# A change to a kernel

A Trainium2 kernel in Tile. Each change is traced through the code before it is run; then its result is given, and at the end why.

## The inputs

From the reference program:

~~~python
D_MODEL = 2048
BATCH = 1
SEQ = 256
DEPTH = 4
N_MIXERS = 3
PLE_DIM = 256
EPS = 1e-6
NEG = -1e30
BIG = 1e4
SB_HEADS = 16
SB_HEAD_DIM = D_MODEL // SB_HEADS
SB_WIDTH = SB_HEADS * SB_HEAD_DIM
SB_QBLOCK = 128
NSA_HEADS = 16
NSA_KV_GROUPS = 4
NSA_HEAD_DIM = D_MODEL // NSA_HEADS
NSA_WIDTH = NSA_HEADS * NSA_HEAD_DIM
NSA_CMP_LEN = 32
NSA_CMP_STRIDE = 16
NSA_SEL_LEN = 64
NSA_SEL_TOPK = 16
NSA_WINDOW = 512
NSA_QBLOCK = 64
NSA_N_BRANCH = 3
NSA_IN_DIM = (NSA_HEADS * NSA_HEAD_DIM + 6 * NSA_KV_GROUPS * NSA_HEAD_DIM
              + NSA_N_BRANCH * NSA_HEADS + NSA_WIDTH)
GM_GROUPS = 16
GM_CHUNK = 128
GM_WIDTH = D_MODEL
GM_GROUP_DIM = GM_WIDTH // GM_GROUPS
N_A = (DEPTH + 2) // 3
N_B = (DEPTH + 1) // 3
N_C = DEPTH // 3
kernel_name = "hybrid_sb_nsa_gmlp_decoder"
_drawn_inputs = setup_inputs
def setup_inputs(seed: int = 0) -> dict:
    key = jax.random.key(seed)
    ks = jax.random.split(key, 24)
    f32 = jnp.float32
    def normal(k, shape, scale):
        return jax.random.normal(k, shape, f32) * scale
    Dh = NSA_HEAD_DIM
    return {
        "x": normal(ks[0], (BATCH, SEQ, D_MODEL), 1.0),
        "p": normal(ks[1], (DEPTH, BATCH, SEQ, PLE_DIM), 1.0),
        "norm_g": 1.0 + normal(ks[2], (DEPTH, D_MODEL), 0.02),
        "final_norm_g": 1.0 + normal(ks[3], (D_MODEL,), 0.02),
        "ple_proj": normal(ks[4], (DEPTH, PLE_DIM, D_MODEL), PLE_DIM ** -0.5),
        "ple_gate": normal(ks[5], (DEPTH, D_MODEL, D_MODEL), D_MODEL ** -0.5),
        "sb_w_in": normal(ks[6], (N_A, D_MODEL, 4 * SB_WIDTH), D_MODEL ** -0.5),
        "sb_w_out": normal(ks[7], (N_A, SB_WIDTH, D_MODEL), SB_WIDTH ** -0.5),
        "nsa_w_in": normal(ks[8], (N_B, D_MODEL, NSA_IN_DIM), D_MODEL ** -0.5),
        "nsa_cmp_pos_k": normal(ks[9], (N_B, NSA_CMP_LEN, Dh), 0.1),
        "nsa_cmp_pos_v": normal(ks[10], (N_B, NSA_CMP_LEN, Dh), 0.1),
        "nsa_cmp_k_w1": normal(ks[11], (N_B, NSA_CMP_LEN * Dh, Dh), (NSA_CMP_LEN * Dh) ** -0.5),
        "nsa_cmp_k_w2": normal(ks[12], (N_B, Dh, Dh), Dh ** -0.5),
        "nsa_cmp_v_w1": normal(ks[13], (N_B, NSA_CMP_LEN * Dh, Dh), (NSA_CMP_LEN * Dh) ** -0.5),
        "nsa_cmp_v_w2": normal(ks[14], (N_B, Dh, Dh), Dh ** -0.5),
        "nsa_w_out": normal(ks[15], (N_B, NSA_WIDTH, D_MODEL), NSA_WIDTH ** -0.5),
        "gm_w_in": normal(ks[16], (N_C, D_MODEL, 3 * GM_WIDTH), D_MODEL ** -0.5),
        "gm_v_norm_g": 1.0 + normal(ks[17], (N_C, GM_WIDTH), 0.02),
        "gm_w_s": normal(ks[18], (N_C, GM_GROUPS, GM_CHUNK, GM_CHUNK), GM_CHUNK ** -0.5),
        "gm_b_s": 1.0 + normal(ks[19], (N_C, GM_GROUPS, GM_CHUNK), 0.1),
        "gm_w_out": normal(ks[20], (N_C, GM_WIDTH, D_MODEL), GM_WIDTH ** -0.5),
    }
def setup_inputs(seed=0):
    import zlib
    import numpy as np
    out = dict(_drawn_inputs(seed))
    spreads = {}
    factors = {'norm_g': 3.312,
     'final_norm_g': 2.936,
     'nsa_cmp_pos_k': 8.0,
     'nsa_cmp_pos_v': 3.666,
     'gm_v_norm_g': 8.0}
    for name, (base, spread) in spreads.items():
        noise = np.random.default_rng([zlib.crc32(name.encode()), seed]).standard_normal(out[name].shape)
        drawn = base * np.exp(spread * noise) if base else spread * noise
        out[name] = __import__('jax').numpy.asarray(drawn.astype(out[name].dtype))
    for name, factor in factors.items():
        out[name] = (out[name] * factor).astype(out[name].dtype)
    return out
~~~

## The kernel

This version passes the check below.

~~~python
from contextlib import ExitStack
import numpy as np
import concourse.bass as bass
import concourse.tile as tile
from concourse import mybir
from concourse._compat import with_exitstack
F32 = mybir.dt.float32
F32R = mybir.dt.float32r
AF = mybir.ActivationFunctionType
ALU = mybir.AluOpType
AX = mybir.AxisListType
P = 128
D = 2048
S = 256
KT = D // P
DEPTH = 4
EPS = 1e-6
HD = 128
H = 16
G = 4
NCMP = 15
CMP_LEN = 32
CMP_STRIDE = 16
SCALE = HD ** -0.5
BIG = 1e30
SLOPES = [float(s) for s in np.exp2(-8.0 * np.arange(1, H + 1) / H).astype(np.float32)]
LNEXP = "natural_log_exp_and_others"
EXP = "exp_and_others"
FINAL_G, VNORM_G = DEPTH, DEPTH + 1
RAW_BUFS = 3
SPLIT_AHEAD = 3
LEAD = 4
class Trunk:
    def __init__(self, ctx, tc, a, out):
        self.tc, self.nc, self.a, self.out = tc, tc.nc, a, out
        ec = ctx.enter_context
        self.const = ec(tc.tile_pool(name="const", bufs=1))
        self.wp = ec(tc.tile_pool(name="wp", bufs=1))
        self.tmp = ec(tc.tile_pool(name="tmp", bufs=2))
        self.acc = ec(tc.tile_pool(name="acc", bufs=3, space=bass.MemoryType.PSUM))
        self.pp = ec(tc.tile_pool(name="pp", bufs=1, space=bass.MemoryType.PSUM))
        ec(tc.manual_schedule())
        self.steps, self.units, self.bg, self.urgent = [], [], [], []
        self.before_load, self.before_cut, self.after_cut = {}, {}, {}
        c = self.const
        self.x = c.tile([P, KT, S], F32, name="x")
        self.act = [c.tile([P, KT, 2, S], F32R, name=f"act{i}") for i in range(2)]
        self.ssq = c.tile([P, S], F32, name="ssq")
        self.pools = []
        self.psplit = c.tile([P, 2, 2, S], F32R, name="psplit")
    def bank(self, tag):
        return self.pp.tile([P, 512], F32, tag=tag, name=f"ps_{tag}")
    def split(self, hi, lo, src, scale=None):
        nc = self.nc
        if scale is None:
            nc.scalar.activation(hi, src, AF.Copy)
            nc.vector.tensor_sub(lo, src, hi.bitcast(F32))
        else:
            nc.scalar.activation(hi, src, AF.Copy, scale=scale)
            nc.vector.scalar_tensor_tensor(lo, src, scale, hi.bitcast(F32), op0=ALU.mult,
                                           op1=ALU.subtract)
    def stacked(self, out, src, row):
        self.nc.scalar.activation(out, src, AF.Copy)
        r = slice(row, row + 32)
        self.nc.vector.tensor_sub(out[r], src[r], out[r].bitcast(F32))
    def mm3(self, out, l, r, start=False, stop=False):
        mm = self.nc.tensor.matmul
        mm(out, l[0], r[0], start=start, stop=False, skip_group_check=True)
        mm(out, l[0], r[1], start=False, stop=False, skip_group_check=True)
        mm(out, l[1], r[0], start=False, stop=stop, skip_group_check=True)
    def g_of(self, row, k):
        return self.gv[:, row * KT + k:row * KT + k + 1]
    def hook(self, f):
        self.steps.append((None, f))
    def unit(self, ap, cols, pe, split=True):
        self.steps.append((len(self.units), pe))
        self.units.append((ap, cols, split))
    def load(self):
        raw = self.wp.tile([P, 2, 1024], F32, name="raw", bufs=RAW_BUFS)
        i = self.loaded
        (a, n, _), (b, m, _) = (self.units + [(None, 0, None)])[i:i + 2]
        step = b.offset - a.offset if m and a.tensor.name == b.tensor.name else 0
        if n == m and step > 0 and i not in self.before_load:
            self.nc.sync.dma_start(raw[:, :, :n], bass.AP(tensor=a.tensor, offset=a.offset,
                                                          ap=[[n, P], [step, 2], [1, n]]))
        else:
            for j, (ap, c) in enumerate(((a, n), (b, m))):
                if i + j in self.before_load:
                    self.before_load[i + j]()
                for n, t in enumerate(self.pieces(i + j, c)):
                    if n:
                        self.load_tile(n)
                    self.nc.sync.dma_start(raw[:, j, t], ap[:, t])
        for j in range(2):
            self.raw[i + j] = raw[:, j]
        self.loaded += 2
    def pieces(self, i, cols):
        n = cols // 2 if i == 0 else cols
        return [slice(c, c + n) for c in range(0, cols, n)] if cols else []
    def cut(self):
        _, cols, split = self.units[self.n_cut]
        if self.n_cut in self.before_cut:
            self.before_cut[self.n_cut]()
        raw = self.raw.pop(self.n_cut)
        if split:
            wh = self.wp.tile([P, 1024], F32R, name="wh", bufs=SPLIT_AHEAD + 1)
            wl = self.wp.tile([P, 1024], F32R, name="wl", bufs=SPLIT_AHEAD + 1)
            for n, t in enumerate(self.pieces(self.n_cut, cols)):
                if n:
                    self.cut_tile(n)
                self.split(wh[:, t], wl[:, t], raw[:, t])
            self.ops[self.n_cut] = (wh, wl)
        else:
            self.ops[self.n_cut] = (raw, None)
        if self.n_cut in self.after_cut:
            self.after_cut[self.n_cut]()
        self.n_cut += 1
    def run(self):
        self.raw, self.ops, self.loaded, self.n_cut = {}, {}, 0, 0
        n = len(self.units)
        for i, f in self.steps:
            if i is None:
                f()
                continue
            while self.urgent:
                g = self.urgent.pop(0)
                if next(g, True) is None:
                    self.bg.append(g)
            while self.n_cut <= min(i + SPLIT_AHEAD, n - 1):
                while self.loaded <= min(self.n_cut // 2 * 2 + 2 * RAW_BUFS - 2, n - 1):
                    self.load()
                self.cut()
            self.resume()
            f(*self.ops.pop(i))
    def resume(self):
        self.bg += self.urgent
        self.urgent = []
        for g in list(self.bg):
            try:
                next(g)
            except StopIteration:
                self.bg.remove(g)
    def drain(self):
        while self.bg or self.urgent:
            self.resume()
    def fm(self, w, n, act, post):
        for u in self.fm_units(w, n, act, post):
            self.unit(*u)
    def fm_lead(self, tiles, between=None):
        us = [self.fm_units(*t, bank="A" if i == LEAD - 1 else None)
              for i, t in enumerate(tiles[:LEAD])]
        for h in range(2):
            if h == 1 and between:
                between()
            for u in us:
                self.unit(*u[h])
        for t in tiles[LEAD:]:
            self.fm(*t)
    def fm_units(self, w, n, act, post, joined=False, bank=None):
        st = {}
        def half(hf):
            def pe(wh, wl):
                mm = self.nc.tensor.matmul
                if hf == 0:
                    st["ps"] = (self.bank(bank).rearrange("p (a s) -> p a s", a=2) if bank else
                                self.acc.tile([P, 2, S], F32, name="acc"))
                ps = st["ps"]
                for j in range(8):
                    k = hf * 8 + j
                    if joined:
                        c = slice(j * P, (j + 1) * P)
                        self.mm3(ps[:, 0], (wh[:, c], wl[:, c]), (act[:, k, 0], act[:, k, 1]),
                                 start=k == 0, stop=k == KT - 1)
                        continue
                    mm(ps, wh[:, j * P:(j + 1) * P], act[:, k], start=k == 0, stop=False,
                       skip_group_check=True)
                    mm(ps[:, 0], wl[:, j * P:(j + 1) * P], act[:, k, 0], start=False,
                       stop=k == KT - 1, skip_group_check=True)
                if hf == 1:
                    self.bg.append(post(ps))
            return pe
        return [(w[n, hf], 1024, half(hf)) for hf in range(2)]
    def tm_units(self, w, nb, act, post, banks=None):
        st = {}
        def part(q):
            def pe(wh, wl):
                mm = self.nc.tensor.matmul
                if q == 0:
                    st["ps"] = [self.bank(b) for b in banks] if banks else [
                        self.acc.tile([P, 512], F32, name="acc") for _ in range(2)]
                for i in range(2):
                    ps = st["ps"][i]
                    t = slice(i * P, (i + 1) * P)
                    for j in range(2):
                        k = 2 * q + j
                        w_h, w_l = wh[:, j * 512:(j + 1) * 512], wl[:, j * 512:(j + 1) * 512]
                        mm(ps, act[:, k, 0, t], w_h, start=k == 0, stop=False)
                        mm(ps, act[:, k, 0, t], w_l, start=False, stop=False)
                        mm(ps, act[:, k, 1, t], w_h, start=False, stop=k == KT - 1)
                if q == 7:
                    self.urgent.append(post(st["ps"]))
            return pe
        return [(w[nb, q], 1024, part(q)) for q in range(8)]
    def tm(self, w, nb, act, post):
        for u in self.tm_units(w, nb, act, post):
            self.unit(*u)
    def joined(self, ps, out):
        t = self.tmp.tile([P, S], F32, name="t_lo")
        self.nc.scalar.activation(t, ps[:, 1], AF.Copy)
        self.nc.vector.tensor_add(out, ps[:, 0], t)
    def scaled(self, ps, by, out=None):
        j = self.tmp.tile([P, S], F32, name="t_join")
        self.joined(ps, j)
        out = j if out is None else out
        self.nc.vector.tensor_mul(out, j, by)
        return out
    def constants(self):
        nc, c, a = self.nc, self.const, self.a
        nc.scalar.preload_act_table_set(LNEXP)
        self.gv = c.tile([P, 6 * KT], F32, name="gv")
        nc.scalar.dma_start(self.gv, a["gvec"])
        self.ones = c.tile([P, P], F32, name="ones")
        self.ident = c.tile([P, P], F32, name="ident")
        self.tri = c.tile([P, P], F32R, name="tri")
        self.nones = c.tile([P, P], F32R, name="nones")
        t = self.tmp.tile([P, P], F32, name="tri32", bufs=1)
        nc.vector.memset(self.ones, 1.0)
        nc.vector.memset(t, -1.0)
        nc.vector.tensor_copy(self.nones, t)
        nc.gpsimd.affine_select(t, t, pattern=[[-1, P]], base=0, channel_multiplier=1,
                                compare_op=ALU.is_ge, fill=0.0)
        nc.vector.tensor_copy(self.tri, t)
        nc.gpsimd.affine_select(self.ident, self.ones, pattern=[[-1, P]], base=0,
                                channel_multiplier=1, compare_op=ALU.is_equal, fill=0.0)
    def load_tile(self, k, n=1):
        self.nc.sync.dma_start(self.x[:, k:k + n], self.a["xT"][:, k:k + n])
    def cut_tile(self, k):
        self.split(self.act[0][:, k, 0], self.act[0][:, k, 1], self.x[:, k], self.g_of(0, k))
    def load_x(self):
        nc = self.nc
        def load(q):
            return lambda: self.load_tile(2 * q, 2 if q else 1)
        def cut(q):
            def f():
                for k in range(2 * q, 2 * q + 2 if q else 1):
                    self.cut_tile(k)
            return f
        sums = self.tmp.tile([P, 4, S], F32, name="proj")[:, :2]
        def squares(q):
            def f():
                t = sums
                if q:
                    t = self.bank("AB"[q % 2]).rearrange("p (a b) -> p a b", a=2)
                nc.scalar.activation(t, self.x[:, 2 * q:2 * q + 2], AF.Square)
                if q:
                    nc.vector.tensor_add(sums, sums, t)
                if q == KT // 2 - 1:
                    nc.vector.tensor_add(self.ssq, sums[:, 0], sums[:, 1])
            return f
        for q in range(KT // 2):
            self.before_load[2 * q] = load(q)
            self.before_cut[2 * q] = cut(q)
            self.after_cut[2 * q + 1] = squares(q)
    def square(self, k):
        nc = self.nc
        if k == 0:
            nc.gpsimd.tensor_mul(self.ssq, self.x[:, k], self.x[:, k])
        else:
            sq = self.tmp.tile([P, S], F32, name="sq")
            nc.gpsimd.tensor_mul(sq, self.x[:, k], self.x[:, k])
            nc.gpsimd.tensor_add(self.ssq, self.ssq, sq)
    def rsqrt(self, out, ms, t):
        nc = self.nc
        nc.scalar.activation(t, ms, AF.Ln)
        nc.scalar.activation(out, t, AF.Exp, scale=-0.5)
        nc.vector.tensor_scalar(ms, ms, -0.5, None, op0=ALU.mult)
        nc.vector.tensor_mul(ms, ms, out)
        nc.vector.tensor_mul(ms, ms, out)
        nc.vector.scalar_tensor_tensor(out, ms, 1.5, out, op0=ALU.add, op1=ALU.mult)
    def rstd(self):
        nc = self.nc
        ps = self.bank("E")
        mm = nc.tensor.matmul
        mm(ps[:, :S], self.ones, self.ssq, start=True, stop=True)
        for i in range(2):
            mm(ps[:, S + i:S + i + 1], self.ssq[:, i * P:(i + 1) * P], self.ones[:, :1],
               start=False, stop=True, skip_group_check=True)
        w = S + 2
        ms, t, self.r = (self.tmp.tile([P, S + 2], F32, name=n, bufs=1)
                         for n in ("ms", "ms_t", "rstd"))
        nc.scalar.preload_act_table_set(LNEXP)
        nc.vector.tensor_scalar(ms, ps[:, :w], 1.0 / D, EPS, op0=ALU.mult, op1=ALU.add)
        self.rsqrt(self.r, ms, t)
        self.rb = self.r[:, :S]
        self.rq = self.tmp.tile([P, S], F32, name="rstd_q", bufs=1)
        nc.vector.tensor_scalar(self.rq, self.r[:, :S], SCALE, None, op0=ALU.mult)
    def rt(self, i):
        return self.r[:, S + i:S + i + 1]
    def begin_layer(self, layer, name):
        def f():
            self.close_pools()
            self.mid = self.open_pool(name)
            self.bg.append(gen())
        def gen():
            for _ in range(KT - 2 if layer == 0 else 3):
                yield
            self.rstd()
            p = self.tmp.tile([P, 4, S], F32, name="proj")[:, :2]
            self.nc.sync.dma_start(p, self.a["pT"][layer])
            for _ in range(2 * RAW_BUFS):
                yield
            self.split(self.psplit[:, :, 0], self.psplit[:, :, 1], p)
        self.hook(f)
    def open_pool(self, name):
        stack = ExitStack()
        self.pools.append(stack)
        return stack.enter_context(self.tc.tile_pool(name=name, bufs=1))
    def close_pools(self, keep=0):
        self.drain()
        while len(self.pools) > keep:
            self.pools.pop().close()
    def out_proj(self, w, act_in, act_out, between=None):
        nc = self.nc
        def post_of(n):
            def gen(ps):
                xk = self.x[:, n]
                nc.vector.tensor_add(xk, ps[:, 0], xk)
                nc.vector.tensor_add(xk, ps[:, 1], xk)
                yield
                self.split(act_out[:, n, 0], act_out[:, n, 1], xk)
            return gen
        self.fm_lead([(w, n, act_in, post_of(n)) for n in range(KT)], between)
    def ple(self, layer, act_in, act_out):
        nc, a = self.nc, self.a
        st = {}
        def proj(q):
            def pe(wh, wl):
                ps = [self.bank("A"), self.bank("B")]
                p = self.psplit
                for j in range(4):
                    o = ps[j // 2][:, (j % 2) * S:(j % 2 + 1) * S]
                    for k in range(2):
                        c = slice(k * 512 + j * P, k * 512 + (j + 1) * P)
                        self.mm3(o, (wh[:, c], wl[:, c]), (p[:, k, 0], p[:, k, 1]), start=k == 0,
                                 stop=k == 1)
                def gen():
                    t = self.tmp.tile([P, 4, S], F32, name="proj")
                    for j in range(2):
                        nc.scalar.activation(t[:, 2 * j:2 * j + 2],
                                             ps[j].rearrange("p (a b) -> p a b", a=2), AF.Copy)
                    st["proj"] = t
                    return
                    yield
                self.bg.append(gen())
            return pe
        def post_of(n):
            def gen(ps):
                xk = self.x[:, n]
                sg = self.tmp.tile([P, S], F32, name="sg")
                pr = st["proj"][:, n % 4]
                last = layer + 1 == DEPTH and n + 1 == KT
                if last:
                    self.last = ps, pr
                    return
                self.joined(ps, sg)
                yield
                nc.scalar.activation(sg, sg, AF.Sigmoid)
                nc.vector.tensor_mul(sg, sg, pr)
                nc.vector.tensor_add(xk, xk, sg)
                self.square(n)
                yield
                if layer + 1 < DEPTH:
                    self.split(act_out[:, n, 0], act_out[:, n, 1], xk, self.g_of(layer + 1, n))
                else:
                    nc.scalar.activation(xk, xk, AF.Copy, scale=self.g_of(FINAL_G, n))
            return gen
        def proj_unit(q):
            self.unit(a["ple_proj"][layer, q], 1024, proj(q))
        tiles = [(a["ple_gate"][layer], n, act_in, post_of(n)) for n in range(KT)]
        self.fm_lead(tiles[:3], between=lambda: proj_unit(0))
        self.fm(*tiles[3])
        for q in range(1, 4):
            proj_unit(q)
            for n in range(4 * q, 4 * q + 4):
                last = layer + 1 == DEPTH and n + 1 == KT
                for u in self.fm_units(*tiles[n], joined=last):
                    self.unit(*u)
    def last_norm(self):
        nc = self.nc
        x, m = self.x, self.mid
        xk = x[:, KT - 1]
        ps, pr = self.last
        sg, sq, msh, t, r, eps = (m.tile([P, w], F32, name=n) for n, w in (
            ("gate", S), ("sq", S), ("msh", S), ("ln", S), ("r", S), ("eps", 1)))
        nc.vector.memset(eps, EPS)
        sums, rp = self.bank("E")[:, :S], self.bank("D")
        mm = nc.tensor.matmul
        mm(sums, self.ones, self.ssq, start=True, stop=True)
        nc.scalar.activation(sg, ps[:, 0], AF.Sigmoid)
        nc.scalar.preload_act_table_set(LNEXP)
        nc.vector.tensor_mul(sg, sg, pr)
        nc.vector.tensor_add(xk, xk, sg)
        nc.vector.tensor_mul(sq, xk, xk)
        mm(sums, self.ones, sq, start=False, stop=True, skip_group_check=True)
        nc.scalar.activation(t, sums, AF.Ln, scale=1.0 / D, bias=eps)
        nc.scalar.activation(r, t, AF.Exp, scale=-0.5)
        nc.vector.tensor_scalar(msh, sums, -0.5 / D, -0.5 * EPS, op0=ALU.mult, op1=ALU.add)
        nc.scalar.activation(xk, xk, AF.Copy, scale=self.g_of(FINAL_G, KT - 1))
        nc.vector.tensor_mul(msh, msh, r)
        nc.vector.tensor_mul(msh, msh, r)
        nc.vector.scalar_tensor_tensor(rp[:, :S], msh, 1.5, r, op0=ALU.add, op1=ALU.mult)
        nc.gpsimd.tensor_scalar(t, msh, 1.5, None, op0=ALU.add)
        nc.gpsimd.tensor_mul(t, t, r)
        o = [m.tile([P, n, S], F32, name=f"o{i}") for i, n in enumerate((1, 2, 3, 2, 3, 2, 3))]
        k = 0
        for i, y in enumerate(o):
            n = y.shape[1]
            e, q, by = ((nc.vector, nc.sync, rp[:, :S]), (nc.gpsimd, nc.scalar, t))[i in (1, 5)]
            e.tensor_mul(y, x[:, k:k + n], by[:, None].to_broadcast([P, n, S]))
            q.dma_start(self.out[:, k:k + n], y)
            k += n
    def sb(self, layer, j, act_in, act_out):
        nc, a = self.nc, self.a
        w = a["sb_qkz"][j]
        st = {}
        W = S + P
        v_bufs = 2 if layer == 0 else 1
        def v_post(hg):
            def gen(ps):
                v = self.mid.tile([P, 2, 512], F32R, name="v", bufs=v_bufs)
                v1 = self.mid.tile([P, 512], F32, name="v1", bufs=v_bufs)
                self.split(v[:, 0], v[:, 1], ps[0], self.rt(0))
                nc.scalar.activation(v1, ps[1], AF.Copy, scale=self.rt(1))
                st["v", hg] = v, v1
                return
                yield
            return gen
        def qk_post(h, which):
            def gen(ps):
                n = S if which == "q" else P
                t = self.mid.tile([P, S], F32, name=which + "32", bufs=2)
                self.scaled(ps, self.rq if which == "q" else self.rb, t)
                yield
                o = self.mid.tile([P, 2, n], F32R, name=which, bufs=2)
                self.split(o[:, 0], o[:, 1], t[:, :n])
                st[which, h] = o, t
                if which == "k":
                    yield
                    yield
                    yield from attend(h)
            return gen
        def clear(t):
            d = t.rearrange("p (a b) -> p a b", b=P)[:, 0:3:2]
            nc.gpsimd.affine_select(d, d, pattern=[[0, 2], [1, P]], base=-1,
                                    channel_multiplier=-1, compare_op=ALU.is_ge, fill=0.0)
        def attend(h):
            mm = nc.tensor.matmul
            (q, q32), (k, k32) = st.pop(("q", h)), st.pop(("k", h))
            z = self.bank("AB"[h % 2])
            zf, zl, zd = z[:, :S], z[:, S:W], z[:, P:S]
            self.mm3(zf, (k[:, 0], k[:, 1]), (q[:, 0], q[:, 1]), start=True, stop=True)
            mm(zl, k32[:, P:], q32[:, P:], start=False, stop=True, skip_group_check=True)
            yield
            sp = self.mid.tile([P, W], F32, name="e32", bufs=2)
            nc.vector.tensor_scalar(sp, z[:, :W], 40.0, None, op0=ALU.min)
            nc.scalar.activation(sp, sp, AF.Exp)
            nc.scalar.activation(sp, sp, AF.Ln, bias=1.0)
            nc.vector.tensor_max(sp, z[:, :W], sp)
            clear(sp)
            yield
            s2 = self.mid.tile([P, 2, W], F32R, name="s2")
            self.split(s2[:, 0], s2[:, 1], sp)
            yield
            yield
            for b in range(2):
                mm(z[:, :W], self.tri, s2[:, b], start=False, stop=False, skip_group_check=True)
                mm(zd, self.nones, s2[:, b, S:], start=False, stop=b == 1, skip_group_check=True)
            t = self.mid.tile([P, W], F32, name="e32", bufs=2)
            al = self.mid.tile([P, 2, S], F32R, name="al")
            yield
            nc.scalar.activation(t, z[:, :W], AF.Exp)
            clear(t)
            yield
            self.split(al[:, 0], al[:, 1], t[:, :S])
            yield
            yield
            v, v1 = st["v", h // 4]
            d = slice((h % 4) * HD, (h % 4 + 1) * HD)
            o = self.bank("CD"[h % 2])
            self.mm3(o[:, :S], (v[:, 0, d], v[:, 1, d]), (al[:, 0], al[:, 1]), start=True)
            mm(o[:, P:S], v1[:, d], t[:, S:], start=False, stop=True, skip_group_check=True)
            yield
            self.head_out(st, h, o[:, :S], 2)
        self.begin_layer(layer, f"sb{j}")
        nz = 0
        for hg, n_z in enumerate((4, 4, 1, 7)):
            if layer == 0 and hg == 0:
                for us in zip(*(self.tm_units(a["sb_v"][j], i, act_in, v_post(i), b)
                                for i, b in enumerate((None, "CD")))):
                    for u in us:
                        self.unit(*u)
            elif layer or hg > 1:
                self.tm(a["sb_v"][j], hg, act_in, v_post(hg))
            for h in range(4 * hg, 4 * hg + 4):
                self.fm(w, h, act_in, qk_post(h, "q"))
                self.fm(w, KT + h, act_in, qk_post(h, "k"))
            for _ in range(n_z):
                self.fm(w, 2 * KT + nz, act_in, self.z_post(st, nz, act_out))
                nz += 1
        self.out_proj(a["sb_w_out"][j], act_out, act_in, self.gated(st, 4))
    def head_out(self, st, h, src, bufs):
        if h % 4 == 0:
            st["o", h // 4] = self.mid.tile([P, 4, S], F32, name="o", bufs=bufs)
        self.nc.scalar.activation(st["o", h // 4][:, h % 4], src, AF.Copy)
        st["done", h] = True
    def z_post(self, st, h, act_out):
        nc = self.nc
        def gen(ps):
            hg = h // 4
            if h % 4 == 0:
                st["z", hg] = self.mid.tile([P, 4, S], F32, name="zg", bufs=1)
            z = st["z", hg]
            self.scaled(ps, self.rb, z[:, h % 4])
            if h % 4 < 3:
                return
            while not all(st.get(("done", 4 * hg + i)) for i in range(4)):
                yield
            o = st["o", hg]
            nc.scalar.activation(z, z, AF.Silu)
            nc.scalar.preload_act_table_set(LNEXP)
            for i in range(0, 4, 2):
                if hg < 3:
                    yield
                k = slice(4 * hg + i, 4 * hg + i + 2)
                nc.vector.tensor_mul(o[:, i:i + 2], o[:, i:i + 2], z[:, i:i + 2])
                self.split(act_out[:, k, 0], act_out[:, k, 1], o[:, i:i + 2])
            st["gated", hg] = True
        return gen
    def gated(self, st, n):
        def f():
            while not all(st.get(("gated", i)) for i in range(n)):
                self.resume()
        return lambda: self.hook(f)
    def nsa(self, layer, act_in, act_out):
        nc, a = self.nc, self.a
        w, wt = a["nsa_fm"], a["nsa_tm"]
        mm = nc.tensor.matmul
        st = {}
        def begin():
            m = self.mid
            st["k3"] = m.tile([P, 2, 2, S], F32R, name="k3")
            st["v3"] = m.tile([P, 2, S], F32R, name="v3")
            st["v1"] = m.tile([P, 2, 512], F32, name="v1")
            st["kc"] = m.tile([P, G, NCMP], F32, name="kc")
            st["vc"] = m.tile([P, G * HD], F32R, name="vc")
            st["pc3"] = [m.tile([P, 2, 4, 32], F32, name=f"pc3{i}") for i in range(2)]
            for t in st["pc3"]:
                nc.gpsimd.memset(t, 0.0)
            st["gate"] = m.tile([P, 2, 3, H], F32, name="gate")
            st["d1"] = m.tile([P, S], F32, name="d1")
            st["dc"] = m.tile([P, 2, NCMP], F32, name="dc")
            for t, pat, base in ((st["d1"], [[1, S]], -P),
                                 (st["dc"], [[-P, 2], [CMP_STRIDE, NCMP]], CMP_LEN - 1)):
                nc.gpsimd.iota(t, pattern=pat, base=base, channel_multiplier=-1,
                               allow_small_or_imprecise_dtypes=True)
                nc.gpsimd.affine_select(t, t, pattern=[[-s, n] for s, n in pat], base=-base,
                                        channel_multiplier=1, compare_op=ALU.is_ge, fill=-BIG)
            st["d0"] = st["d1"][:, P:]
            st["valid"] = m.tile([P, 1], F32, name="valid")
            nc.gpsimd.affine_select(st["valid"], self.ones[:, :1], pattern=[[0, 1]],
                                    base=-(CMP_LEN - 1), channel_multiplier=1,
                                    compare_op=ALU.is_ge, fill=0.0)
            c = st["c"] = self.open_pool("cmp")
            st["raw"] = [c.tile([P, G, S], F32, name=f"raw{b}") for b in range(2)]
            st["pos"] = [c.tile([P, CMP_LEN], F32, name=f"pos{b}") for b in range(2)]
            st["w2"] = [c.tile([P, HD], F32, name=f"w2{b}") for b in range(2)]
            st["h3"] = c.tile([P, G, 4, 32], F32, name="h3")
            nc.gpsimd.memset(st["h3"], 0.0)
            for b, s in enumerate("kv"):
                nc.sync.dma_start(st["pos"][b], a[f"pos_{s}"])
                nc.sync.dma_start(st["w2"][b], a[f"nsa_cmp_{s}_w2"][0])
        def keys(g):
            t = 4 * g + 4
            return (act_out[:, t], act_out[:, t + 1]) if g < 3 else (st["k3"][:, 0], st["k3"][:, 1])
        def values(g):
            t = act_out[:, 4 * g + 6] if g < 3 else st["v3"]
            return t[:, 0], t[:, 1]
        def cmp_post(b, g):
            def gen(ps):
                t = st["raw"][b]
                self.scaled(ps, self.rb, t[:, g])
                if g == G - 1:
                    x = st["c"].tile([P, CMP_LEN, G, NCMP], F32, name="win")
                    st["win", b] = x
                    half = CMP_STRIDE
                    for i in range(CMP_LEN // half):
                        src = t[:, :, i * half:i * half + NCMP * half].rearrange(
                            "p g (c l) -> p l g c", l=half)
                        ps_ = st["pos"][b][:, i * half:(i + 1) * half]
                        for g2 in range(G):
                            nc.vector.tensor_add(
                                x[:, i * half:(i + 1) * half, g2], src[:, :, g2],
                                ps_[:, :, None].to_broadcast([P, half, NCMP]))
                return
                yield
            return gen
        def cmp_unit(b, q):
            def pe(raw, _):
                if q == 0:
                    st["cps", b] = self.bank("AB"[b])
                ps = st["cps", b]
                n = G * NCMP
                for j in range(8):
                    l = 8 * q + j
                    mm(ps[:, :n], raw[:, j * P:(j + 1) * P],
                       st["win", b][:, l].rearrange("p g c -> p (g c)"), start=l == 0,
                       stop=l == CMP_LEN - 1)
                if q == 3:
                    self.bg.append(cmp_gen(b, ps))
            return pe
        def cmp_gen(b, ps):
            n = G * NCMP
            if b == 0:
                h = st["c"].tile([P, n], F32, name="cmp_h")
                nc.scalar.activation(h, ps[:, :n], AF.Gelu)
            else:
                h3 = st["h3"]
                h = ps[:, :n].rearrange("p (g c) -> p g c", g=G)
                for i in range(3):
                    nc.scalar.activation(h3[:, :, i, :NCMP], h, AF.Gelu)
            nc.scalar.preload_act_table_set(EXP)
            yield
            yield
            yield
            o = self.bank("C")
            if b == 0:
                mm(o[:, :n], st["w2"][0], h, start=True, stop=True)
                nc.vector.tensor_copy(st["kc"].rearrange("p g c -> p (g c)"), o[:, :n])
            else:
                for g in range(G):
                    mm(o[:, g * HD:(g + 1) * HD], h3[:, g].rearrange("p i c -> p (i c)"),
                       st["w2"][1], start=g == 0, stop=g == G - 1, skip_group_check=True)
                self.stacked(st["vc"], o, 64)
        def k_post(b, g):
            def gen(ps):
                t = self.scaled(ps, self.rb)
                yield
                hi, lo = keys(g)
                self.split(hi[:, b], lo[:, b], t)
            return gen
        def v_post(b):
            def gen(ps):
                d = slice(b * HD, (b + 1) * HD)
                n = 3 * HD
                self.split(act_out[:, 6:KT:4, 0, d], act_out[:, 6:KT:4, 1, d],
                           ps[0][:, :n].rearrange("p (g d) -> p g d", g=3), self.rt(0))
                self.split(st["v3"][:, 0, d], st["v3"][:, 1, d], ps[0][:, n:], self.rt(0))
                nc.scalar.activation(st["v1"][:, b], ps[1], AF.Copy, scale=self.rt(1))
                return
                yield
            return gen
        def gate_unit(wh, wl):
            n = 3 * H
            ps = self.acc.tile([P, 2, S], F32, name="acc")
            for k in range(KT):
                c = slice(k * n, (k + 1) * n)
                mm(ps[:n], wh[:, c], act_in[:, k], start=k == 0, stop=False,
                   skip_group_check=True)
                mm(ps[:n, 0], wl[:, c], act_in[:, k, 0], start=False, stop=k == KT - 1,
                   skip_group_check=True)
            self.bg.append(gate_post(ps))
        def gate_post(ps):
            n = 3 * H
            t = st["c"].tile([n, S], F32, name="g_lo")
            e = st["c"].tile([n, S], F32, name="g")
            nc.scalar.activation(t, ps[:n, 1], AF.Copy)
            nc.vector.tensor_add(e, ps[:n, 0], t)
            nc.vector.tensor_mul(e, e, self.rb[:n])
            nc.scalar.activation(e, e, AF.Exp, scale=-1.0)
            nc.vector.tensor_scalar(e, e, 1.0, None, op0=ALU.add)
            yield
            yield
            ps = self.bank("D")
            for i in range(2):
                nc.tensor.transpose(ps[:, i * n:(i + 1) * n], e[:, i * P:(i + 1) * P],
                                    self.ident[:n, :n])
            g = st["gate"].rearrange("p i b h -> p (i b h)")
            nc.vector.reciprocal(g, ps[:, :2 * n])
            nc.vector.tensor_scalar(st["gate"][:, 0, 0], st["gate"][:, 0, 0], st["valid"], None,
                                    op0=ALU.mult)
        def to_heads():
            self.close_pools(keep=1)
            self.mid = self.open_pool("heads")
        def q_post(h):
            def gen(ps):
                q = self.mid.tile([P, S], F32, name="q")
                self.scaled(ps, self.rq, q)
                yield
                qs = self.mid.tile([P, 2, S], F32R, name="qs")
                self.split(qs[:, 0], qs[:, 1], q)
                yield
                yield
                yield from attend(h, q, qs)
            return gen
        def z_post(h):
            def gen(ps):
                z = self.mid.tile([P, S], F32, name="z", bufs=3)
                th = self.mid.tile([P, S], F32, name="th")
                self.scaled(ps, self.rb, z)
                yield
                nc.scalar.activation(th, z, AF.Tanh, scale=0.5)
                yield
                nc.gpsimd.tensor_mul(th, th, z)
                nc.gpsimd.tensor_add(z, z, th)
                while ("o", h) not in st:
                    yield
                o = st["o", h]
                nc.gpsimd.tensor_mul(o, o, z)
                yield
                self.split(act_out[:, h, 0], act_out[:, h, 1], o)
                st["gated", h] = True
            return gen
        def attend(h, q, qs):
            g = h // (H // G)
            m = self.mid
            sa, sb = self.bank("A"), self.bank("B")
            kh, kl = keys(g)
            self.mm3(sa.rearrange("p (b s) -> p b s", b=2), (qs[:, 0, P:], qs[:, 1, P:]), (kh, kl),
                     start=True, stop=True)
            self.mm3(sb[:, :S].rearrange("p (b s) -> p b s", b=2), (qs[:, 0, :P], qs[:, 1, :P]),
                     (kh[:, :, :P], kl[:, :, :P]), start=True)
            for i in range(2):
                mm(sb[:, S + i * NCMP:S + (i + 1) * NCMP], q[:, i * P:(i + 1) * P], st["kc"][:, g],
                   start=False, stop=i == 1, skip_group_check=True)
            p1 = m.tile([P, 2, S], F32, name="p1", bufs=2)
            p0 = m.tile([P, 2, P], F32, name="p0", bufs=2)
            pc = m.tile([P, 2, NCMP], F32, name="pc", bufs=2)
            mx = m.tile([P, 2, 3], F32, name="mx")
            sm = m.tile([P, 2, 3], F32, name="sm")
            srcs = ((p1, st["d1"][:, None].to_broadcast([P, 2, S]),
                     sa.rearrange("p (b s) -> p b s", b=2), mx[:, 1, 1:]),
                    (p0, st["d0"][:, None].to_broadcast([P, 2, P]),
                     sb[:, :S].rearrange("p (b s) -> p b s", b=2), mx[:, 0, 1:]),
                    (pc, st["dc"],
                     sb[:, S:S + 2 * NCMP].rearrange("p (b s) -> p b s", b=2), mx[:, :, 0]))
            yield
            for t, d, s, _ in srcs:
                nc.vector.scalar_tensor_tensor(t, d, SLOPES[h], s, op0=ALU.mult, op1=ALU.add)
            for t, _, _, x in srcs:
                nc.vector.tensor_reduce(x, t, op=ALU.max, axis=AX.X, negate=True)
            parts = []
            for b in range(2):
                parts.append((p1[:, b], 1, b + 1))
                parts.append((p0[:, b], 0, b + 1))
                parts.append((pc[:, b], b, 0))
            yield
            for t, i, b in parts:
                nc.scalar.activation(t, t, AF.Exp, bias=mx[:, i, b:b + 1],
                                     accum_out=sm[:, i, b:b + 1])
            yield
            nc.vector.reciprocal(sm, sm)
            nc.vector.tensor_mul(sm, sm, st["gate"][:, :, :, h])
            pc3 = st["pc3"][h % 2]
            for t, i, b in parts:
                if b == 0:
                    nc.vector.tensor_scalar(pc3[:, i, :3, :NCMP],
                                            t[:, None].to_broadcast([P, 3, NCMP]),
                                            sm[:, i, b:b + 1], None, op0=ALU.mult)
                else:
                    nc.vector.tensor_scalar(t, t, sm[:, i, b:b + 1], None, op0=ALU.mult)
            yield
            yield
            pt = m.tile([P, 2, 2, S], F32R, name="pt")
            pt1 = m.tile([P, 2, P], F32, name="pt1")
            ptc = m.tile([P, S], F32R, name="ptc")
            pss = []
            for b in range(2):
                ps = self.bank("CD"[b])
                for n, (s, o) in enumerate(((p0[:, b], slice(0, P)), (p1[:, b, :P], slice(P, S)),
                                            (p1[:, b, P:], slice(S, S + P)))):
                    nc.tensor.transpose(ps[:, o], s, self.ident)
                nc.tensor.transpose(ps[:, S + P:], pc3[:, b].rearrange("p i c -> p (i c)"),
                                    self.ident)
                pss.append(ps)
            yield
            yield
            for b, ps in enumerate(pss):
                t = slice(b * P, (b + 1) * P)
                self.stacked(ptc[:, t], ps[:, S + P:], 32)
                self.split(pt[:, 0, b], pt[:, 1, b], ps[:, :S])
                nc.scalar.activation(pt1[:, b], ps[:, S:S + P], AF.Copy)
            yield
            yield
            d = slice(g * HD, (g + 1) * HD)
            o = self.bank("E")
            vh, vl = values(g)
            mm(o[:, :S], st["vc"][:, d], ptc, start=True, stop=False, skip_group_check=True)
            for b in range(2):
                e = slice(b * HD, (b + 1) * HD)
                self.mm3(o[:, :S], (vh[:, e], vl[:, e]), (pt[:, 0, b], pt[:, 1, b]))
                mm(o[:, P:S], st["v1"][:, b, d], pt1[:, b], start=False, stop=b == 1,
                   skip_group_check=True)
            yield
            t = m.tile([P, S], F32, name="o", bufs=5)
            nc.scalar.activation(t, o[:, :S], AF.Copy, scale=0.5)
            st["o", h] = t
        def cmp_units(b):
            for q in range(4):
                self.unit(a["cmp_w1"][b, q], 1024, cmp_unit(b, q), split=False)
        self.begin_layer(layer, "nsa")
        self.hook(begin)
        def k_tile(b, g):
            self.fm(w, 24 + 4 * b + g, act_in, k_post(b, g))
        def cmp_tiles(b):
            for g in range(G):
                self.fm(w, 16 + 4 * b + g, act_in, cmp_post(b, g))
        self.tm(wt, 0, act_in, v_post(0))
        cmp_tiles(0)
        self.tm(wt, 1, act_in, v_post(1))
        cmp_units(0)
        cmp_tiles(1)
        self.unit(a["nsa_g"], KT * 3 * H, gate_unit)
        k_tile(0, 0)
        cmp_units(1)
        k_tile(1, 0)
        k_tile(0, 1)
        self.hook(to_heads)
        z = iter(range(H))
        fill = [(1, 1), (0, 2), (1, 2), None, None, (0, 3), None, None, None, (1, 3)] + [None] * 11
        for h in range(H):
            self.fm(w, h, act_in, q_post(h))
            for f in fill[h:h + 1] if h + 1 < H else fill[h:]:
                if f:
                    k_tile(*f)
                else:
                    n = next(z)
                    self.fm(w, 32 + n, act_in, z_post(n))
        self.out_proj(a["nsa_w_out"], act_out, act_in, self.gated(st, H))
    def gmlp(self, layer, act_in, act_out):
        nc, a = self.nc, self.a
        mm = nc.tensor.matmul
        st = {}
        def begin():
            m = self.mid
            st["v"] = m.tile([P, 2, D], F32, name="v")
            st["ws"] = m.tile([P, H, P], F32, name="ws")
            st["b"] = m.tile([P, H, P], F32, name="b")
            st["ss"] = m.tile([P, 2, 4], F32, name="ss")
            nc.sync.dma_start(st["ws"], a["gm_wsT"])
            b = a["gm_b_s"]
            nc.sync.dma_start(st["b"], bass.AP(tensor=b.tensor, offset=b.offset,
                                               ap=[[0, P], [P, H], [1, P]]))
            nc.gpsimd.affine_select(st["ws"], st["ws"], pattern=[[0, H], [1, P]], base=0,
                                    channel_multiplier=-1, compare_op=ALU.is_ge, fill=0.0)
        def v_post(nb):
            def gen(ps):
                for i in range(2):
                    v = st["v"][:, i, nb * 512:(nb + 1) * 512]
                    nc.scalar.activation(v, ps[i], AF.Gelu, scale=self.rt(i))
                for i in range(2):
                    v = st["v"][:, i, nb * 512:(nb + 1) * 512]
                    sq = self.mid.tile([P, 512], F32, name="vsq", bufs=1)
                    nc.scalar.activation(sq, v, AF.Square, accum_out=st["ss"][:, i, nb:nb + 1])
                if nb == 3:
                    ms = self.mid.tile([P, 2], F32, name="vms")
                    t = self.mid.tile([P, 2], F32, name="vt")
                    r = self.mid.tile([P, 2], F32, name="vr")
                    nc.vector.tensor_reduce(ms, st["ss"], op=ALU.add, axis=AX.X)
                    nc.vector.tensor_scalar(ms, ms, 1.0 / D, EPS, op0=ALU.mult, op1=ALU.add)
                    nc.scalar.preload_act_table_set(LNEXP)
                    self.rsqrt(r, ms, t)
                    for i in range(2):
                        nc.vector.tensor_scalar(st["v"][:, i], st["v"][:, i], r[:, i:i + 1], None,
                                                op0=ALU.mult)
                return
                yield
            return gen
        def u_post(n):
            def gen(ps):
                if n % 4 == 0:
                    st["u", n // 4] = self.mid.tile([P, 4, S], F32, name="u", bufs=2)
                u = st["u", n // 4][:, n % 4]
                self.scaled(ps, self.rb, u)
                yield
                nc.scalar.activation(u, u, AF.Gelu)
                yield
                yield
                o = self.bank("AB"[n % 2])
                for i in range(2):
                    mm(o[:, i * P:(i + 1) * P], st["v"][:, i, n * P:(n + 1) * P], st["ws"][:, n],
                       start=i == 0, stop=i == 1, skip_group_check=True)
                yield
                y = self.tmp.tile([P, S], F32, name="sg")
                nc.vector.scalar_tensor_tensor(
                    y.rearrange("p (i t) -> p i t", i=2),
                    o[:, :S].rearrange("p (i t) -> p i t", i=2), self.g_of(VNORM_G, n),
                    st["b"][:, n][:, None].to_broadcast([P, 2, P]), op0=ALU.mult, op1=ALU.add)
                nc.vector.tensor_mul(u, u, y)
            return gen
        def z_post(n):
            def gen(ps):
                z = self.tmp.tile([P, S], F32, name="sg")
                u = st["u", n // 4][:, n % 4]
                self.scaled(ps, self.rb, z)
                yield
                nc.scalar.activation(z, z, AF.Silu)
                nc.vector.tensor_mul(z, z, u)
                yield
                self.split(act_out[:, n, 0], act_out[:, n, 1], z)
            return gen
        self.begin_layer(layer, "gmlp")
        self.hook(begin)
        for nb in range(4):
            self.tm(a["gm_v"], nb, act_in, v_post(nb))
        for b in range(4):
            for n in range(4 * b, 4 * b + 4):
                self.fm(a["gm_uz"], n, act_in, u_post(n))
            for n in range(4 * b, 4 * b + 4):
                self.fm(a["gm_uz"], KT + n, act_in, z_post(n))
        self.out_proj(a["gm_w_out"], act_out, act_in)
    def build(self):
        self.constants()
        self.load_x()
        for layer in range(DEPTH):
            a0, a1 = self.act[layer % 2], self.act[1 - layer % 2]
            if layer % 3 == 0:
                self.sb(layer, layer // 3, a0, a1)
            elif layer % 3 == 1:
                self.nsa(layer, a0, a1)
            else:
                self.gmlp(layer, a0, a1)
            self.ple(layer, a0, a1)
        self.run()
        self.close_pools()
        self.mid = self.open_pool("end")
        self.last_norm()
        self.close_pools()
@with_exitstack
def trunk_kernel(ctx: ExitStack, tc: tile.TileContext, a, out):
    Trunk(ctx, tc, a, out).build()
def _fm(w):
    n = w.shape[1] // P
    return np.ascontiguousarray(w.reshape(2, 8, P, n, P).transpose(3, 0, 2, 1, 4)).reshape(
        n, 2, P, 1024)
def _tm(w):
    n = w.shape[1] // 512
    return np.ascontiguousarray(w.reshape(8, 2, P, n, 512).transpose(3, 0, 2, 1, 4)).reshape(
        n, 8, P, 1024)
def _col(g):
    return g.reshape(KT, P).T
def _arrays(i):
    r = {}
    r["xT"] = i["x"][0].T.reshape(KT, P, S).transpose(1, 0, 2)
    r["pT"] = i["p"][:, 0].transpose(0, 2, 1).reshape(DEPTH, 2, P, S).transpose(0, 2, 1, 3)
    r["gvec"] = np.concatenate(
        [_col(g) for g in i["norm_g"]] + [_col(i["final_norm_g"]), _col(i["gm_v_norm_g"][0])], 1)
    w = i["sb_w_in"]
    r["sb_qkz"] = np.stack([np.concatenate([_fm(x[:, :2 * D]), _fm(x[:, 3 * D:])]) for x in w])
    r["sb_v"] = np.stack([_tm(x[:, 2 * D:3 * D]) for x in w])
    r["sb_w_out"] = np.stack([_fm(x) for x in i["sb_w_out"]])
    r["ple_gate"] = np.stack([_fm(x) for x in i["ple_gate"]])
    r["ple_proj"] = i["ple_proj"].reshape(DEPTH, 2, P, 4, 512).transpose(0, 3, 2, 1, 4).reshape(
        DEPTH, 4, P, 1024)
    w = i["nsa_w_in"][0]
    o = np.cumsum([0, D, 512, 512, 512, 512, 512, 512, 3 * H, D]).tolist()
    c = [w[:, s:e] for s, e in zip(o, o[1:])]
    r["nsa_fm"] = np.concatenate([_fm(c[n]) for n in (0, 1, 2, 3, 5, 8)])
    r["nsa_tm"] = np.concatenate([_tm(c[n]) for n in (4, 6)])
    r["nsa_g"] = c[7].reshape(KT, P, 3 * H).transpose(1, 0, 2).reshape(P, KT * 3 * H)
    r["cmp_w1"] = np.stack([i[f"nsa_cmp_{s}_w1"][0].reshape(4, 8, P, HD).transpose(0, 2, 1, 3)
                            .reshape(4, P, 1024) for s in "kv"])
    for s in "kv":
        r[f"pos_{s}"] = i[f"nsa_cmp_pos_{s}"][0].T
        r[f"nsa_cmp_{s}_w2"] = i[f"nsa_cmp_{s}_w2"]
    r["nsa_w_out"] = _fm(i["nsa_w_out"][0])
    w = i["gm_w_in"][0]
    r["gm_uz"] = np.concatenate([_fm(w[:, :D]), _fm(w[:, 2 * D:])])
    r["gm_v"] = _tm(w[:, D:2 * D])
    r["gm_wsT"] = i["gm_w_s"][0].transpose(2, 0, 1)
    r["gm_b_s"] = i["gm_b_s"][0]
    r["gm_w_out"] = _fm(i["gm_w_out"][0])
    return {k: np.ascontiguousarray(v) for k, v in r.items()}
def kernel(**inputs):
    import concourse.bacc as bacc
    from concourse.bass_utils import run_bass_kernel_spmd
    nc = bacc.Bacc("TRN2", target_bir_lowering=False, num_devices=1)
    arrays, aps = {}, {}
    for name, v in _arrays({k: np.asarray(v) for k, v in inputs.items()}).items():
        arrays[f"in_{name}"] = v
        aps[name] = nc.dram_tensor(f"in_{name}", v.shape, mybir.dt.from_np(v.dtype),
                                   kind="ExternalInput").ap()
    out = nc.dram_tensor("out_T", (P, KT, S), F32, kind="ExternalOutput").ap()
    with tile.TileContext(nc) as tc:
        trunk_kernel(tc, aps, out)
    r = run_bass_kernel_spmd(nc, [arrays], core_ids=[0])
    got = np.asarray(r.results[0]["out_T"])
    return np.ascontiguousarray(got.transpose(2, 1, 0)).reshape(1, S, D)
~~~

## The check

Each version is built for the chip and then run in the instruction-level simulator with its race detector on. The run must end, and the outputs must be finite and agree with the reference within bounds. A version can fail by a data race, a semaphore race, a deadlock, NaN or inf, wrong values, a read of memory that it has not written, or a refusal by the build. The simulator fills memory that was never written with NaN and refuses most reads of bytes that still belong to an earlier tile. Tile gives a tile its slot at its first write; tiles of one tag take their slots in the order in which the code first writes them, while other ready work may be reordered; a deadlock over slots is found when the kernel is built.

## Change 1, to the kernel above

~~~diff
--- before.py
+++ after.py
@@ -424,7 +424,7 @@
         w = a["sb_qkz"][j]
         st = {}
         W = S + P
-        v_bufs = 2 if layer == 0 else 1
+        v_bufs = 2
         def v_post(hg):
             def gen(ps):
                 v = self.mid.tile([P, 2, 512], F32R, name="v", bufs=v_bufs)
@@ -493,7 +493,7 @@
             self.head_out(st, h, o[:, :S], 2)
         self.begin_layer(layer, f"sb{j}")
         nz = 0
-        for hg, n_z in enumerate((4, 4, 1, 7)):
+        for hg, n_z in enumerate((4, 4, 0, 8)):
             if layer == 0 and hg == 0:
                 for us in zip(*(self.tm_units(a["sb_v"][j], i, act_in, v_post(i), b)
                                 for i, b in enumerate((None, "CD")))):
@@ -783,7 +783,8 @@
                                     self.ident)
                 pss.append(ps)
             yield
-            yield
+            if h + 1 < H:
+                yield
             for b, ps in enumerate(pss):
                 t = slice(b * P, (b + 1) * P)
                 self.stacked(ptc[:, t], ps[:, S + P:], 32)
~~~

### Trace

1. The hunks, in order:
   - `v_bufs = 2` on both `sb` layers: tags `v` (4096 B per slot) and `v1` (2048 B) gain a slot in pool `sb1`.
   - `(4, 4, 0, 8)`: z tile 8 moves from after heads 8..11 to after heads 12..15. It touches tags `zg` (bufs 1), `o` (bufs 2), `acc`, and the unit and load order.
   - In the NSA `attend`, head 15 drops one of the two yields after its transposes. It touches banks C, D, E and tags `pt`, `pt1`, `ptc`, `o` (bufs 5).

2. Space: does `sb1` overflow with 6 KiB more? Pool `sb0` already holds the same tags with two `v` slots, and the same `const`, `wp` and `tmp` pools lie under it. `close_pools()` empties the stack before each `open_pool(name)`. `sb1` becomes the size of `sb0`, which is no new maximum.

3. Slots of `v`: without z8, is v(2) still wanted when v(3) is written? With u the last unit of k11, the post's segments run at R1 scaled, R2 split, R4 scores, R5 softplus, R6 `s2`, R8 tri, R9 exp, R10 `al`, R12 value matmul, R13 `head_out`. `self.tm(a["sb_v"][j], 3, ...)` takes u+1..u+8, and its urgent post runs about R9, before head 11's R12. One slot would be reused too early; with two, v(3) takes v(1)'s slot, last read by head 7. Eight z units, eight v(2) units and sixteen q/k units lie between, so it is free. v(2) takes v(0)'s slot on both layers, after group 0. Closed.

4. PSUM `acc`, three slots: after k11, `tm` takes two. k11's tile is read at R1, before u+1 runs its matmuls. q12 then takes k11's slot, and k12 takes a `tm` slot whose urgent post ran before the next cut. No wait points forward.

5. Count of z: 4+4+0+8 = 16, so nz runs 0..15 and `2 * KT + nz` ends at 47, inside 48 tiles. First z8 trip: `zg` is still in the slot of group 1, whose reads end with `z_post(7)` a few resumes after head 7, long before.
   - Middle trip, z11 to z12: z11's post is appended after unit s. Resume s+1 does scaled and Silu, s+2 the first pair, s+3 the second pair. z12's post is appended after s+2 and first runs in s+3, behind z11 in `bg`. So the old `zg` is read before the new one is written.
   - Last trip, z15: `while not all(st.get(("done", ...` needs heads 12..15. Head 15 ends at R13 while z15 arrives after sixteen units, so the loop closes.

6. Tag `o`: o(2) takes o(0)'s slot and o(3) takes o(1)'s at head 12. `z_post(7)` reads o(1) shortly after head 7's R13, well before head 12. o(2) and o(3) live to the end, with no fifth tile. No cycle.

7. Out projection: the first halves read act_out k 0..7, gated with groups 0 and 1. The second halves come after `self.gated(st, 4)`, which resumes until groups 2 and 3 have set `st["gated", hg]`. Bank A of the fourth lead tile was last used by head 14, long finished.

8. Loads: z8 moves two units, so parity holds. Layer 3 has odd parity because of the single `nsa_g` unit, so k15's second half pairs with z8's first: same tensor, 17 half-tiles apart, step positive, both 1024 wide. The AP `[[n, P], [step, 2], [1, n]]` describes exactly those two. k11 with `sb_v` has different names and takes the separate branch.

9. NSA head 15, with u0 the last unit of q15: scores R4, transposes R9, copies R10 (was R11), E matmuls R12, `o` write R13.
   - Head 14 is four units earlier: copies R7, E matmuls R9, E read R10. Is single-slot `pt` rewritten before head 14's matmuls? The first write is R10 against reads at R9, so no. `ptc` and `pt1` follow the same times.
   - E: head 14's read at R10 precedes head 15's write at R12.
   - C and D: transposes stay at R9, after head 14's R7 copies. The copies still follow their transposes in the code, and Tile's dependencies order them across engines.

10. NSA `o`, five slots: o(15) needs o(10)'s. `fill` gives z0..z9 before q15 and z10 right after. z10's post starts at R3, multiplies at R5 and splits at R6, so o(10) is finished before R13. z15's post first runs at R13 behind head 15 in `bg` and finds `("o", 15)`.

11. No fault stands. The riskiest access is head 15's write of `pt` at R10, one resume behind head 14's `self.mm3(o[:, :S], ...)` at R9. It closes because both of head 14's `self.mm3(o[:, :S], ...)` calls are issued before it. The v(3) write is covered by `v_bufs = 2`. Arithmetic is unchanged. The forecast is that the version passes.

Verdict before the run: it passes the check (chance of passing: 94 in 100).

### Result

The version passed the check. It also gave the right result on a Trainium2 chip.

## Why change 1 passed

A near version deadlocked:

~~~text
DeadlockException: Deadlock detected!
Tile v_18185 (needed by I-18187, InstActivation from kernel.py::59) is waiting for a slot of tag 'v' (without tag= or offset=, a tile's tag is its name) of pool 'sb1' (bufs=1); all of that tag's slots are held by v_17511.
Tile raw_18239 (needed by I-18240, InstDMACopy from kernel.py::84) is waiting for a slot of tag 'raw' (without tag= or offset=, a tile's tag is its name) of pool 'wp' (bufs=3); all of that tag's slots are held by raw_18091, raw_18140, raw_18190.
[cut]
~~~

From that version to this one:

~~~diff
--- before.py
+++ after.py
@@ -425,5 +425,5 @@
         st = {}
         W = S + P
-        v_bufs = 2 if layer == 0 else 1
+        v_bufs = 2
         def v_post(hg):
             def gen(ps):
~~~

The tightest point is group 3's `v` in layer 3. Counting head 11's segments from its last k unit, `self.tm(a["sb_v"][j], 3, ...)` fills the next eight units. Its urgent post is issued just before R9. R9's `Exp`, R10's split into `al` and R12's value matmul follow.

With one slot, the first write of the new `v`, the ScalarE copy in `split`, needs group 2's slot. Group 2 is last read at R12. R12 needs `al`, whose ScalarE work is queued behind the blocked copy, and the kernel's `tc.manual_schedule()` makes each engine issue its instructions in the order written. That closes the cycle.

The near version's message reports it: `v_18185`, needed by an `InstActivation`, waits for tag `v` of `sb1` (bufs=1), held by `v_17511`. These are likely groups 3 and 2. The `raw` wait is likely a consequence, since later cuts stand behind the same copy.

`v_bufs = 2` gives group 3 the slot of group 1, last read by head 7. In the kernel before the change one slot sufficed because z tile 8 put two units in between. The copy then came after R10, and R12 needed nothing from ScalarE behind it. The rule comes from the code's issue order, which `tc.manual_schedule()` fixes, and the message.

The trace in hindsight. The forecast was right. Step 3 decided it: it placed the group 3 post "about R9" against R12 and gave group 3 the slot of group 1. The step left the cycle itself unstated. A read at R12 after the write is not enough to deadlock: in the kernel before the change the write precedes R11 and R12 still reads later. The `Exp` and `al` work behind the copy on ScalarE makes the difference. The result settles the doubts over space, `acc`, `zg`, `o` and NSA head 15's shorter wait for this version; the chip's right result is reported separately. The near version gave no program, so nothing of it reached a chip.

To carry over. When, under `manual_schedule`, filler units between a generator's pending steps and the next write of a one-slot tag are removed, check whether the old tile's last reader needs work queued on the writing engine behind that write. If it does, and `tc.manual_schedule()` fixes that engine's order, a second slot is one cure, and its previous reader should be found too; keeping filler units so that the write comes behind that work is another.
